# A change to a kernel

A Trainium2 kernel in raw Bass. Each change is traced through the code before it is run; then its result is given, and at the end why.

## The inputs

From the reference program:

~~~python
D_MODEL = 1024
BATCH = 1
SEQ = 1024
DEPTH = 1
GLA_HEADS = 4
GLA_DV = D_MODEL // GLA_HEADS
GLA_DK = GLA_DV // 2
GLA_RANK = 16
GLA_TAU = 16.0
GLA_CHUNK = 64
SWA_HD = 64
SWA_HEADS = D_MODEL // SWA_HD
SWA_KV_HEADS = 2
SWA_WINDOW = 128
ROPE_DIM = SWA_HD // 4
ROPE_THETA = 500000.0
D_FF = 2816
CONV_W = 3
N_BRANCH = 2
LN_EPS = 1e-5
RMS_EPS = 1e-6
ALPHA = (2.0 * DEPTH) ** 0.25
BETA = (8.0 * DEPTH) ** -0.25
N_MOD = 6
SPLITS = (
    GLA_HEADS * GLA_DK,
    GLA_HEADS * GLA_DK,
    GLA_HEADS * GLA_DV,
    GLA_HEADS * GLA_DV,
    GLA_RANK,
    SWA_HEADS * SWA_HD,
    SWA_KV_HEADS * SWA_HD,
    SWA_KV_HEADS * SWA_HD,
    N_BRANCH * D_MODEL,
)
D_IN = sum(SPLITS)
SPLIT_POINTS = tuple(int(v) for v in np.cumsum(SPLITS)[:-1])
_first_inputs = first_inputs
_narrow_inputs = first_inputs
DEPTH_2 = 2
GRID_W = 64
CTX_LEN = 256
N_EVEN = (DEPTH_2 + 1) // 2
N_ODD = DEPTH_2 // 2
NORM_EPS = 1e-6
ROPE_BASE = 10000.0
RET_HEADS = 8
RET_HD = 64
RWKV_HEADS = 8
def setup_inputs(seed=0):
    out = dict(first_inputs(seed))
    for name, value in second_inputs(seed + 1).items():
        if name != "x":
            out[name + "_2"] = value
    return out
def setup_inputs(seed=0):
    import zlib
    import numpy as np
    out = dict(_drawn_inputs(seed))
    spreads = {}
    factors = {}
    for name, (base, spread) in spreads.items():
        noise = np.random.default_rng([zlib.crc32(name.encode()), seed]).standard_normal(out[name].shape)
        drawn = base * np.exp(spread * noise) if base else spread * noise
        out[name] = __import__('jax').numpy.asarray(drawn.astype(out[name].dtype))
    for name, factor in factors.items():
        out[name] = (out[name] * factor).astype(out[name].dtype)
    return out
~~~

## The kernel

This version passes the check below. Parts that the changes do not touch are left out, as marked.

~~~python
import math
from collections import namedtuple
from contextlib import ExitStack, contextmanager
import numpy as np
import concourse.bass as bass
from concourse import mybir
F32 = mybir.dt.float32
I32 = mybir.dt.int32
U32 = mybir.dt.uint32
F32R = mybir.dt.float32r
ALU = mybir.AluOpType
ACT = mybir.ActivationFunctionType
AX_X = mybir.AxisListType.X
P = 128
D = 1024
KC = D // P
SEQ = 1024
NT = SEQ // P
CTX = 256
NTC = CTX // P
ALL = CTX + SEQ
NTA = ALL // P
D_FF = 2816
FC = D_FF // P
ALPHA = 2.0 ** 0.25
DMA = 16
# ... lines 27 to 30 left out
        def sb(label, shape, dt=F32):
            return mem.enter_context(nc.sbuf_tensor(f"{name}_{label}", shape, dt))
        def ps(label, shape=(P, 512), dt=F32):
            return mem.enter_context(nc.psum_tensor(f"{name}_{label}", list(shape), dt))
# ... lines 35 to 38 left out
def rows(start, n=P):
    return bass.ds(start, n)
def col_view(vec):
    return vec.rearrange("(k p) -> p k", p=P)
def ada_stage(nc, jobs):
    W = 512
    for n, (cs, w, b, out) in enumerate(jobs):
        M, N = len(cs), w.shape[1]
# ... lines 47 to 50 left out
            bias = sb("bias", [M, N])
# ... lines 52 to 107 left out
def gemm_stage(nc, name, hi, lo, kc, ntiles, w, out, width=512):
    N = w.shape[1]
# ... lines 110 to 119 left out
    with stage(nc, name, "w_even", "w_odd", "hi_done", "lo_done", "mm", "act_free", "dve_free", "out_even", "out_odd") as (block, s, sb, ps):
        w_buf = sb("w_buf", [P, 2, kc, width])
        w_hi = sb("w_hi", [P, 2, kc, width], F32R) if split else w_buf
        w_lo = sb("w_lo", [P, 2, kc, width], F32R) if split else None
        o_buf = sb("o_buf", [P, 2, ntiles, width])
        acc = [ps(f"acc{i}") for i in range(nb)]
        w_v = w.rearrange("(k p) n -> p k n", p=P)
        o_v = out.rearrange("(t p) n -> p t n", p=P)
        def strips(eng, body, behind=None):
# ... lines 129 to 150 left out
            def load(st, par, col, wd):
                if not isinstance(st, int) or st >= 2:
                    if split:
                        sp.wait_ge(s.lo_done, st - 1)
                    else:
                        sp.wait_ge(s.mm, (st - 1) * ntiles)
                sp.dma_start(w_buf[:, par, :, :wd], w_v[:, :, bass.ds(col, wd)]).then_inc((s.w_even, s.w_odd)[par], DMA)
# ... lines 158 to 176 left out
        def evacuate(eng, which, free):
            def body(st, par, col, wd):
                if not isinstance(st, int) or st >= 2:
                    eng.wait_ge(s.out_even if par == 0 else s.out_odd, (st - par) * (DMA // 2))
                for t in range(which, ntiles, 2):
                    bank = (par * ntiles + t) % nb
# ... lines 183 to 190 left out
        def _(act):
            act.sem_inc(s.act_free, nb // 2)
            def split_hi(st, par, col, wd):
                if split:
                    act.wait_ge((s.w_even, s.w_odd)[par], (st - par) * (DMA // 2) + DMA)
                    if not isinstance(st, int) or st >= 2:
                        act.wait_ge(s.mm, (st - 1) * ntiles)
                    act.activation(w_hi[:, par, :, :wd], w_buf[:, par, :, :wd], ACT.Copy).then_inc(s.hi_done, 1)
            strips(act, split_hi, evacuate(act, 0, s.act_free))
        @block.vector
        def _(dve):
            dve.sem_inc(s.dve_free, nb // 2)
            def split_lo(st, par, col, wd):
                if split:
                    dve.wait_ge(s.hi_done, st + 1)
                    dve.tensor_tensor(w_lo[:, par, :, :wd], w_buf[:, par, :, :wd], w_hi[:, par, :, :wd], ALU.subtract).then_inc(s.lo_done, 1)
            strips(dve, split_lo, evacuate(dve, 1, s.dve_free))
        @block.gpsimd
        def _(pool):
            def store(st, par, col, wd):
                pool.wait_ge(s.act_free, (st + 1) * half + nb // 2)
                pool.wait_ge(s.dve_free, (st + 1) * half + nb // 2)
                pool.dma_start(o_v[:, :, bass.ds(col, wd)], o_buf[:, par, :, :wd]).then_inc(
                    s.out_even if par == 0 else s.out_odd, DMA)
# ... lines 215 to 220 stand in the diff
    with stage(nc, name, "rows_in", "x_even", "x_odd", "r_even", "r_odd", "gated", "x_free", "chain", "xn", "turned", "ps_free", "var", "std", "kept_even", "kept_odd", "cols") as (block, s, sb, ps):
        x = sb("x", [P, 2, D])
        r = sb("r", [P, 2, D]) if res is not None else None
        gate_row = sb("gate_row", [P, D]) if res is not None else None
# ... lines 225 to 232 left out
        acc = [ps(f"acc{i}") for i in range(4)]
# ... lines 234 to 280 left out
            def store(i, par):
                if keeps:
                    pool.wait_ge(s.chain, 2 * i + par + 1)
                    pool.dma_start(keep[bass.ds(i * (2 * P) + par * P, P), :],
                                   (xn if final is not None else x)[:, par]).then_inc((s.kept_even, s.kept_odd)[par], DMA)
# ... lines 286 to 371 left out
C_Q, C_K, C_V, C_R, C_LR, C_QB, C_GA, C_GB = 0, 512, 1024, 2048, 3072, 3088, 4368, 5392
GH, GDK, GDV, CH = 4, 128, 256, 64
LN_END = (D // P) * P
def gla_tables():
    j, i = np.arange(P)[:, None], np.arange(P)[None, :]
    same = (j // CH) == (i // CH)
    prefix = (same & (j <= i)).astype(np.float32) / 16.0
# ... lines 379 to 387 stand in the diff
        blr = sb("blr", [1, 512])
        ones = sb("ones", [1, P])
# ... lines 390 to 398 left out
        e_cum = sb("e_cum", [P, 512])
# ... lines 400 to 409 left out
        sq = sb("sq", [P, GDV])
        ss = sb("ss", [P, GH])
# ... lines 412 to 417 stand in the diff
        pg = ps("pg", [P, 1024])
        po = ps("po", [P, GH, GDV])
        pl = ps("pl")
        @block.sync
        def _(sp):
            sp.dma_start(wlr[:], w_lr).then_inc(s.const, DMA)
            sp.dma_start(blr[:], b_lr.rearrange("(a n) -> a n", a=1)).then_inc(s.const, DMA)
            sp.dma_start(prefix[:], t_prefix).then_inc(s.const, DMA)
            sp.dma_start(suffix[:], t_suffix).then_inc(s.const, DMA)
            sp.dma_start(causal[:], t_causal).then_inc(s.const, DMA)
            for h in range(GH):
                sp.dma_start(g_row[:, h, :], norm_g.partition_broadcast(P)).then_inc(s.const, DMA)
            def load(i, par):
                if not isinstance(i, int):
                    sp.wait_ge(s.y, 2 * i + (par - 1))
# ... lines 433 to 438 stand in the diff
                load(i, 0)
# ... lines 440 to 448 stand in the diff
        @block.tensor
        def _(pe):
            pe.wait_ge(s.const, 9 * DMA)
            pe.wait_ge(s.init, 1)
            def turn(t, par):
                x = x_all[:, par]
                arrived(pe, t, par)
                pe.transpose(pl[:16, :P], x[:, C_LR:C_LR + 16], ident[:]).then_inc(s.lrT, 1)
                for h in range(GH):
                    pe.transpose(pq[:, h * P:(h + 1) * P], x[:, C_Q + h * P:C_Q + (h + 1) * P], ident[:])
                for h in range(GH):
                    op = pe.transpose(pk[:, h * P:(h + 1) * P], x[:, C_K + h * P:C_K + (h + 1) * P], ident[:])
                op.then_inc(s.turned, 1)
# ... lines 462 to 465 left out
            def attend(t, par, more):
# ... lines 467 to 504 left out
        def _(act):
# ... lines 506 to 508 left out
            def log_gate(t):
# ... lines 510 to 514 left out
                act.activation(za[:], za[:], ACT.Ln, bias=1.0).then_inc(s.ln1, 1)
            def body(t, par, more):
                act.wait_ge(s.gsum, t + 1)
                act.activation(e_cum[:], pg[:, :512], ACT.Exp)
                act.activation(e_suf[:], pg[:, 512:], ACT.Exp).then_inc(s.e_cum, 1)
                act.wait_ge(s.dmid, t + 1)
                act.activation(e_up[:], dmid[:], ACT.Exp)
                act.activation(e_dn[:], dmid[:], ACT.Exp, scale=-1.0).then_inc(s.e_mid, 1)
                if more:
                    low_rank(t + 1)
                arrived(act, t, par)
                if not isinstance(t, int) or t:
# ... lines 527 to 532 stand in the diff
                for h in range(GH):
                    act.activation(sq[:], po[:, h, :], ACT.Square, accum_out=ss[:, h:h + 1])
                    act.drain()
                act.sem_inc(s.sq, 1)
                act.wait_ge(s.var, t + 1)
                act.activation(rs[:], ss[:], ACT.Sqrt).then_inc(s.std, 1)
# ... lines 539 to 617 left out
SH, SHD, SKV = 16, 64, 2
NEG = -1.0e30
ROPE_F = 8
# ... lines 621 to 626 left out
def swa_tables():
# ... lines 628 to 630 left out
    mask = np.concatenate([prev, cur], 1).astype(np.float32)
    first = np.concatenate([np.full((P, P), NEG), cur], 1).astype(np.float32)
    freq = (500000.0 ** (-(np.arange(0, 16, 2, dtype=np.float32) / 16))).astype(np.float32)
    return mask, first, np.tile(freq, NT)[None, :]
def reduced_sine(dve, out, ang, turns, quarter):
# ... lines 636 to 645 left out
    dve.scalar_tensor_tensor(out, turns, -PI_3, out, ALU.mult, ALU.add)
    dve.drain()
    if quarter:
        dve.tensor_scalar(out, out, quarter * TWO_PI, None, ALU.add)
# ... lines 650 to 661 stand in the diff
        ang = sb("ang", [P, NT, ROPE_F])
        turns = sb("turns", [P, NT, ROPE_F])
# ... lines 664 to 670 stand in the diff
        qT = sb("qT", [P, 8, P])
        kT = sb("kT", [P, 2, 2, P])
        vv = sb("vv", [P, 2, P])
        sc = sb("sc", [P, 2, 4, 256])
# ... lines 675 to 842 stand in the diff
                dve.tensor_reduce(mx[:, hs].rearrange("p (b a) -> p a b", a=2), sc[:, g % 2].rearrange("p (a b) k -> p a b k", a=2), AX_X, ALU.max)
                dve.drain()
                dve.tensor_tensor(mx[:, hs], mx[:, hs], sink[:, hs], ALU.max)
                dve.drain()
                dve.tensor_scalar(nm[:, hs], mx[:, hs], -1.0, None, ALU.mult)
# ... lines 848 to 891 stand in the diff
        taps = sb("taps", [P, 4, 2 * FC])
        w_buf = sb("w_buf", [P, 2, KC, P])
        w_hi = sb("w_hi", [P, 2, 2, KC, P], F32R)
        w_lo = sb("w_lo", [P, 2, 2, KC, P], F32R)
        cv = sb("cv", [P, 2, SEQ])
        acc = [[ps(f"acc{i}{j}", [P, SEQ]) for j in range(2)] for i in range(2)]
        w_v = w_up.rearrange("(k p) n -> p k n", p=P)
        def strips(eng, body, behind):
# ... lines 900 to 938 left out
            def split_hi(j, par):
                act.wait_ge(s.w_in, j * (2 * DMA) + 2 * DMA)
                if not isinstance(j, int):
                    act.wait_ge(s.mm, (j - 1) * 2)
                act.activation(w_hi[:, par], w_buf[:], ACT.Copy).then_inc(s.hi_done, 1)
# ... lines 944 to 961 left out
            def split_lo(j, par):
                dve.wait_ge(s.hi_done, j + 1)
                dve.tensor_tensor(w_lo[:, par], w_buf[:], w_hi[:, par], ALU.subtract).then_inc(s.lo_done, 1)
# ... lines 965 to 978 left out
def turn_stage(nc, name, ident, parts, ntiles, hi, lo, gates=None):
# ... lines 980 to 984 left out
        acc = [ps(f"acc{i}") for i in range(4)]
# ... lines 986 to 988 left out
            def load(i, par):
                if not isinstance(i, int):
                    sp.wait_ge(s.turned, 4 * i + (2 * par - 2))
                t = rows(i * (2 * P) + par * P)
                for n in range(len(parts)):
                    sp.dma_start(x[:, par, n], parts[n][t, :]).then_inc((s.x_even, s.x_odd)[par], DMA)
                    if gates:
                        sp.dma_start(z[:, par, n], gates[n][t, :]).then_inc((s.x_even, s.x_odd)[par], DMA)
# ... lines 997 to 1037 left out
            def multiply(i, par):
                if gates:
                    dve.wait_ge(s.silu, 2 * i + par + 1)
                    dve.tensor_tensor(x[:, par], x[:, par], z[:, par], ALU.mult).then_inc(s.gated, 1)
# ... lines 1042 to 1056 left out
HN, HD = 8, 64
# ... lines 1058 to 1062 left out
    ang = np.concatenate([(t // 64).astype(np.float32)[:, None] * inv, (t % 64).astype(np.float32)[:, None] * inv], -1).astype(np.float32)
# ... lines 1064 to 1068 left out
    pos = np.arange(P, dtype=np.float32)
# ... lines 1070 to 1089 left out
        kv = sb("kv", [P, NTA, 2, 4, HD])
        run = sb("run", [P, 2, 2, 4, HD])
        qT = sb("qT", [P, 4, P])
        kT = sb("kT", [P, 4, P])
        qd = sb("qd", [P, 2, 2, 4, P])
        am = sb("am", [P, 2, 2, 4, P])
        sq = sb("sq", [P, HN, HD])
# ... lines 1097 to 1104 left out
        po = ps("po", [P, HN, HD])
        cur = sb("cur", [P, 2, 1024])
        st = sb("st", [P, 2, 2, 4, P])
# ... lines 1108 to 1140 left out
            def store(i, par):
                sp.wait_ge(s.y, 2 * i + par + 1)
                sp.dma_start(YB2[rows(i * (2 * P) + par * P), 0:512], y[:].rearrange("p h d -> p (h d)")).then_inc(s.stored, DMA)
# ... lines 1144 to 1346 left out
    before, behind = np.ones((P, NTA), np.float32), np.ones((P, NTA), np.float32)
    before[0, 0] = before[0, NTC] = 0.0
# ... lines 1349 to 1362 left out
        sq = sb("sq", [P, HN, HD])
# ... lines 1364 to 1370 left out
        pt = ps("pt", [P, 2, P])
        pl = [[ps(f"pl{i}{d}") for d in range(2)] for i in range(2)]
        def tiles(eng, body, ahead=None):
# ... lines 1374 to 1396 left out
            def load(i, par, which):
                for n in which:
                    off = (1, 0, 2)[n]
                    sp.dma_start(x[:, par, n], U2p[rows(i * (2 * P) + (par * P + off)), U_SHIFT:EVEN_IN]).then_inc(
                        (s.side_even, s.side_odd)[par] if n else (s.self_even, s.self_odd)[par], DMA)
# ... lines 1402 to 1430 left out
            def store(t, par, ahead):
                ahead()
                pool.wait_ge(s.k_done, t + 1)
                done = (s.stored_even, s.stored_odd)[par]
                pool.dma_start(PC[rows(t * P), 1024:1536], okk[:, par]).then_inc(done, DMA)
                pool.dma_start(PC[rows(t * P), 1536:], dots[:, par]).then_inc(done, DMA)
                pool.dma_start(PD[:, rows(t * P), :].rearrange("d p n -> p d n"), od[:, par].rearrange("p d a n -> p d (a n)")).then_inc(done, DMA)
# ... lines 1438 to 1531 left out
BASE = 16
# ... lines 1533 to 1536 left out
    sums = np.zeros((2, P, 3, P), np.float32)
# ... lines 1538 to 1542 left out
        before = (j < t) if d == 0 else (j > t)
# ... lines 1544 to 1569 left out
    def in_order(part):
        for at in range(-3, UNITS + 1):
            for what, ahead in PERIOD:
                n = at + ahead
                if 0 <= n < UNITS:
                    part(what, n, n // 2, n % 2)
# ... lines 1576 to 1588 left out
        sums = sb("sums", [P, 2, 3, P])
# ... lines 1590 to 1599 left out
        kT = sb("kT", [P, 4, P])
# ... lines 1601 to 1606 left out
        T = sb("T", [P, HN, P])
# ... lines 1608 to 1929 left out
        sq = sb("sq", [P, HN, HD])
        mean = sb("mean", [P, HN, 1])
        var = sb("var", [P, HN, 1])
# ... lines 1933 to 1964 left out
            def store(i, par):
                pool.wait_ge(s.y_done, 2 * i + par + 1)
                pool.dma_start(YB2[rows(i * (2 * P) + par * P), 512:1024], y[:, par]).then_inc((s.stored_even, s.stored_odd)[par], DMA)
# ... lines 1968 to 2026 left out
GRID_C, GRID_R = 64, 16
# ... lines 2028 to 2032 left out
    ang = (np.float32(2.0 * math.pi / SEQ) * np.arange(SEQ, dtype=np.float32)[:, None] * bands[None]).astype(np.float32)
# ... lines 2034 to 2043 left out
    before, behind = np.ones((P, NT), np.float32), np.ones((P, NT), np.float32)
    before[0, 0] = 0.0
# ... lines 2046 to 2060 left out
            def load(i, par):
                if not isinstance(i, int):
                    sp.wait_ge(s.y_done, 2 * i + (par - 1))
                for n in range(3):
                    sp.dma_start(x[:, par, n], U3p[rows(i * (2 * P) + (par * P + n)), 0:W]).then_inc((s.x_even, s.x_odd)[par], DMA)
# ... lines 2066 to 2113 left out
        ang = sb("ang", [64, SEQ])
        turns = sb("turns", [64, SEQ])
        arg = sb("arg", [64, SEQ])
# ... lines 2117 to 2203 left out
        acc = [[[ps(f"acc{i}{n}{r}") for r in range(2)] for n in range(2)] for i in range(2)]
# ... lines 2205 to 2267 left out
        acc = [[[ps(f"acc{i}{n}{r}") for r in range(2)] for n in range(2)] for i in range(2)]
# ... lines 2269 to 2377 left out
    lo = np.clip(q - WIN_C // 2, 0, GRID_C - WIN_C)
# ... lines 2379 to 2392 left out
        pt = ps("pt")
        acc = ps("acc")
# ... lines 2395 to 2421 left out
def na_stage(nc, ident, U3, KV3, BIAS, NA):
    NR = 2 * WIN_R - 1
    WK = WIN_R * GRID_C
    NK = WK + CTX
    NP_ = NK // P
    HP = HN // 2
# ... lines 2428 to 2432 left out
        kT = sb("kT", [P, HP * ALL])
        qT = sb("qT", [P, HP * SEQ + GRID_C])
        vc = sb("vc", [P, NTC, 512])
        vl = sb("vl", [P, 2 * NT, 512])
        bias = sb("bias", [P, HP * NR, GRID_C])
        qbd = sb("qbd", [P, 2, P])
        sc = sb("sc", [P, 2, NK])
        mx = sb("mx", [P, 2])
        sm = sb("sm", [P, 4])
        pT = sb("pT", [P, 2, NP_, P])
        y = sb("y", [P, NU, HD])
        pS = [ps(f"pS{i}", [P, 1024]) for i in range(2)]
# ... lines 2445 to 2602 left out
def tables():
    prefix, suffix, causal = gla_tables()
    mask, first, freq = swa_tables()
    rope, dist, q_pos, k_pos = retention_tables()
    sums, ends, pairs, level, eye16 = rwkv_tables()
# ... lines 2608 to 2631 left out
def split_pair(nc, name, tokens):
    with nc.sbuf_tensor(f"{name}_hi", [P, KC, tokens], F32R) as hi, nc.sbuf_tensor(f"{name}_lo", [P, KC, tokens], F32R) as lo:
        yield hi, lo
def program(nc, T):
    def scratch(name, *shape):
        return nc.dram_tensor(name, shape, F32, kind="Internal").ap()
# ... lines 2638 to 2644 stand in the diff
    PC, PD = scratch("PC", ALL, 3 * 512 + HN), scratch("PD", 2, ALL, 3 * 512)
    RW = scratch("RW", 2, ALL, 512)
    AD = [scratch(f"AD{d}", HN * NB * (BASE * P + BASE)) for d in range(2)]
    TD = [[scratch(f"TD{d}{k}", HN * NB * (BASE * P + BASE)) for k in range(2)] for d in range(2)]
# ... lines 2649 to 2660 left out
    with nc.sbuf_tensor("ident", [P, P], F32) as ident:
        start_stage(nc, ident, T["t_eye"], (U2p, U3p))
        ada_stage(nc, [([T["c"][0]], T["w_ada"][0], T["b_ada"][0], mod1)]
                  + [([T["c_2"][0], T["c_ctx_2"]], T["ada_w_2"][n], T["ada_b_2"][n], mod2[n]) for n in range(2)])
        with split_pair(nc, "h1", SEQ) as (hi, lo):
# ... lines 2666 to 2674 stand in the diff
        with nc.sbuf_tensor("fT", [P, FC, SEQ], F32) as fT:
            with split_pair(nc, "h2", SEQ) as (hi, lo):
                hT = fT[:, 0:KC, :]
# ... lines 2678 to 2722 left out
    arrays, T = {}, {}
# ... lines 2724 to 2726 left out
        T[name] = nc.dram_tensor(f"in_{name}", a.shape, mybir.dt.from_np(a.dtype), kind="ExternalInput").ap()
# ... lines 2728 to 2731 left out
~~~

## The check

Each version is built for the chip and then run in the instruction-level simulator with its race detector on. The run must end, and the outputs must be finite and agree with the reference within bounds. A version can fail by a data race, a semaphore race, a deadlock, NaN or inf, wrong values, a read of memory that it has not written, or a refusal by the build. The simulator fills memory that was never written with NaN and refuses most reads of bytes that still belong to an earlier tile. The race detector takes semaphore waits and drains, with what follows from them, as order. Queue order serves between TensorE's matmuls and transposes, except in the row-tile case below; on another engine it does not order a compute instruction's write after an earlier compute instruction's read, whatever the distance. It also counts as data races, when nothing orders them, two engines on one PSUM bank and 32-partition quadrant, reads included; two matmuls from different row tiles of one tiling mode into one bank and quadrant; and two Pool instructions in which different Q7 cores both read or both write the same 16 partitions, the cores being counted from each operand's start partition. A wait on an engine's compute instruction covers its earlier compute instructions. Most reads of SBUF or PSUM bytes last written under another tensor's name are refused, padding included.

## Change 1, to the kernel above

~~~diff
--- before.py
+++ after.py
@@ -215,6 +215,80 @@
             strips(pool, store)
             pool.wait_ge(s.out_even, DMA * ((total + 1) // 2))
             pool.wait_ge(s.out_odd, DMA * (total // 2))
+RAW = 4
+OUT = 4
+G_SIGNALS = ("g_hi", "g_lo", "g_mm", "g_act", "g_dve") + tuple(f"g_raw{i}" for i in range(RAW)) + tuple(f"g_out{i}" for i in range(OUT))
+def cut(start, stop, parts):
+    wd = -(-(stop - start) // parts // 4) * 4
+    return [(c, min(wd, stop - c)) for c in range(start, stop, wd)]
+def gemm_units(s, sb, ps, hi, lo, nt, w, out, strips):
+    width = max(wd for _, wd in strips)
+    raw = sb("g_raw", [P, RAW, width])
+    w_hi = sb("g_whi", [P, 2, KC, width], F32R)
+    w_lo = sb("g_wlo", [P, 2, KC, width], F32R)
+    o = sb("g_o", [P, OUT, width])
+    acc = [ps(f"g_acc{i}") for i in range(2)]
+    raw_in = (s.g_raw0, s.g_raw1, s.g_raw2, s.g_raw3)
+    stored = (s.g_out0, s.g_out1, s.g_out2, s.g_out3)
+    w_v = w.rearrange("(k p) n -> p k n", p=P)
+    chunks, units = len(strips) * KC, len(strips) * nt
+    def load(eng, c):
+        if c < chunks:
+            col, wd = strips[c // KC]
+            if c >= RAW:
+                eng.wait_ge(s.g_lo, c - RAW + 1)
+            eng.dma_start(raw[:, c % RAW, :wd], w_v[:, c % KC, col:col + wd]).then_inc(raw_in[c % RAW], DMA)
+    def split_hi(act, c):
+        st, k = c // KC, c % KC
+        if c < chunks:
+            wd = strips[st][1]
+            act.wait_ge(raw_in[c % RAW], (c // RAW + 1) * DMA)
+            if st >= 2 and k == 0:
+                act.wait_ge(s.g_mm, (st - 1) * nt)
+            act.activation(w_hi[:, st % 2, k, :wd], raw[:, c % RAW, :wd], ACT.Copy).then_inc(s.g_hi, 1)
+    def split_lo(dve, c):
+        st, k = c // KC, c % KC
+        if c < chunks:
+            wd = strips[st][1]
+            dve.wait_ge(s.g_hi, c + 1)
+            dve.tensor_tensor(w_lo[:, st % 2, k, :wd], raw[:, c % RAW, :wd], w_hi[:, st % 2, k, :wd], ALU.subtract).then_inc(s.g_lo, 1)
+    def multiply(pe, u):
+        st, t = u // nt, u % nt
+        wd, bank, tt = strips[st][1], acc[u % 2], slice(t * P, (t + 1) * P)
+        if t == 0:
+            pe.wait_ge(s.g_lo, (st + 1) * KC)
+        if u >= 2:
+            pe.wait_ge((s.g_act, s.g_dve)[u % 2], u // 2)
+        for k in range(KC):
+            pe.matmul(bank[:, :wd], hi[:, k, tt], w_hi[:, st % 2, k, :wd], start=k == 0, stop=False)
+            pe.matmul(bank[:, :wd], hi[:, k, tt], w_lo[:, st % 2, k, :wd], start=False, stop=False)
+            op = pe.matmul(bank[:, :wd], lo[:, k, tt], w_hi[:, st % 2, k, :wd], start=False, stop=k == KC - 1)
+        op.then_inc(s.g_mm, 1)
+    def freed(eng, u):
+        eng.wait_ge(s.g_mm, u + 1)
+        if u >= OUT:
+            eng.wait_ge(stored[u % OUT], u // OUT * DMA)
+    def evacuate_act(act, u):
+        if u % 2 == 0:
+            freed(act, u)
+            wd = strips[u // nt][1]
+            act.activation(o[:, u % OUT, :wd], acc[0][:, :wd], ACT.Copy).then_inc(s.g_act, 1)
+    def evacuate_dve(dve, u):
+        if u % 2 == 1:
+            freed(dve, u)
+            wd = strips[u // nt][1]
+            dve.tensor_copy(o[:, u % OUT, :wd], acc[1][:, :wd]).then_inc(s.g_dve, 1)
+    def store(eng, u):
+        col, wd = strips[u // nt]
+        eng.wait_ge((s.g_act, s.g_dve)[u % 2], u // 2 + 1)
+        eng.dma_start(out[rows(u % nt * P), col:col + wd], o[:, u % OUT, :wd]).then_inc(stored[u % OUT], DMA)
+    def landed(eng, u):
+        eng.wait_ge(stored[u % OUT], (u // OUT + 1) * DMA)
+    def all_landed(eng):
+        for u in range(units - OUT, units):
+            landed(eng, u)
+    return namedtuple("Units", "units load split_hi split_lo multiply evacuate_act evacuate_dve store landed all_landed")(
+        units, load, split_hi, split_lo, multiply, evacuate_act, evacuate_dve, store, landed, all_landed)
 def norm_stage(nc, name, ident, src, row0, ntiles, hT, tok0, norm=None, scale=None, shift=None, weight=None,
                res=None, gate=None, alpha=1.0, affine=None, keep=None, final=None, res_row0=0):
     eps2 = 1e-5 if norm == "ln" else 1e-6
@@ -379,9 +453,9 @@
     suffix = (same & (j > i)).astype(np.float32) / 16.0
     causal = np.tile((same & (j <= i)).astype(np.uint32), (1, GH))
     return prefix, suffix, causal
-def gla_stage(nc, ident, P1, w_lr, b_lr, norm_g, t_prefix, t_suffix, t_causal, YA):
+def gla_stage(nc, ident, P1, w_lr, b_lr, norm_g, t_prefix, t_suffix, t_causal, YB, Y1):
     with stage(nc, "gla", "const", "init", "x_even", "x_odd", "lrT", "lrT_c", "z", "abs", "ln1", "g", "turned", "gsum", "dmid",
-               "e_cum", "e_mid", "gla_ops", "scoresT", "masked", "kv", "state", "o_done", "sq", "var", "std", "e_gate", "y", "stored") as (block, s, sb, ps):
+               "e_cum", "e_mid", "gla_ops", "scoresT", "masked", "kv", "state", "o_done", "sq", "var", "std", "e_gate", "gb_even", "gb_odd", "b_gate", "b_free", "y", "stored") as (block, s, sb, ps):
         x_all = sb("x_all", [P, 2, C_QB])
         ga = sb("ga", [P, 2, D])
         wlr = sb("wlr", [16, 512])
@@ -412,6 +486,8 @@
         rs = sb("rs", [P, GH])
         eg = sb("eg", [P, 2, D])
         y = sb("y", [P, GH, GDV])
+        gb = sb("gb", [P, 2, D])
+        yb = sb("yb", [P, 2, D])
         pz = ps("pz")
         pq = ps("pq")
         pk = ps("pk")
@@ -433,6 +509,10 @@
                 tile = rows(i * (2 * P) + par * P)
                 sp.dma_start(x_all[:, par], P1[tile, 0:C_QB]).then_inc((s.x_even, s.x_odd)[par], DMA)
                 sp.dma_start(ga[:, par], P1[tile, C_GA:C_GB]).then_inc((s.x_even, s.x_odd)[par], DMA)
+                if not isinstance(i, int):
+                    sp.wait_ge(s.b_free, 2 * i + (par - 1))
+                sp.dma_start(gb[:, par], P1[tile, C_GB:C_GB + D]).then_inc((s.gb_even, s.gb_odd)[par], DMA)
+                sp.dma_start(yb[:, par], YB[tile, :]).then_inc((s.gb_even, s.gb_odd)[par], DMA)
             load(0, 0)
             load(0, 1)
             with sp.Fori(1, NT // 2) as i:
@@ -440,9 +520,18 @@
                 load(i, 1)
         @block.gpsimd
         def _(pool):
-            with pool.Fori(0, NT) as i:
-                pool.wait_ge(s.y, i + 1)
-                pool.dma_start(YA[rows(i * P), :], y[:].rearrange("p h v -> p (h v)")).then_inc(s.stored, DMA)
+            with pool.Fori(0, NT // 2) as i:
+                for par in range(2):
+                    t = 2 * i + par
+                    pool.wait_ge(s.b_gate, t + 1)
+                    pool.tensor_tensor(yb[:, par], yb[:, par], gb[:, par], ALU.mult)
+                    pool.drain()
+                    pool.wait_ge(s.y, t + 1)
+                    yf = y[:].rearrange("p h v -> p (h v)")
+                    pool.tensor_tensor(yf, yf, yb[:, par], ALU.add)
+                    pool.drain()
+                    pool.sem_inc(s.b_free, 1)
+                    pool.dma_start(Y1[rows(i * (2 * P) + par * P), :], yf).then_inc(s.stored, DMA)
             pool.wait_ge(s.stored, NT * DMA)
         def arrived(eng, t, par):
             eng.wait_ge((s.x_even, s.x_odd)[par], (t - par) * DMA + 2 * DMA)
@@ -527,6 +616,8 @@
                     act.wait_ge(s.y, t)
                 act.activation(eg[:, 0], x_all[:, par, C_R:C_R + D], ACT.Sigmoid)
                 act.activation(eg[:, 1], ga[:, par], ACT.Sigmoid).then_inc(s.e_gate, 1)
+                act.wait_ge((s.gb_even, s.gb_odd)[par], (t - par) * DMA + 2 * DMA)
+                act.activation(gb[:, par], gb[:, par], ACT.Sigmoid).then_inc(s.b_gate, 1)
                 if more:
                     log_gate(t + 1)
                 act.wait_ge(s.o_done, t + 1)
@@ -650,12 +741,16 @@
         dve.drain()
     dve.tensor_scalar(out, out, PI_LIM, -PI_LIM, ALU.min, ALU.max)
     dve.drain()
-def swa_stage(nc, ident, P1, pos, sinks, t_mask, t_first, t_freq, YA, Y1):
-    with stage(nc, "swa", "const", "init", "arg", "table", "x_even", "x_odd", "g_even", "g_odd", "roped", "turned", "qkT", "scores", "s_done", "s_free",
-               "neg_max", "probs", "p_turned", "p_copied", "p_free", "pv", "e_gate", "y", "stored") as (block, s, sb, ps):
+QB_STRIPS = 3
+IN_STRIPS = cut(C_QB, C_GA, QB_STRIPS) + cut(C_GA, C_GB + D, 4) + cut(0, C_QB, 7)
+SWA_STEPS = 11
+SWA_FROM = QB_STRIPS * NT
+def in_swa_stage(nc, ident, hi, lo, w_in, P1, pos, sinks, t_mask, t_first, t_freq, YB):
+    with stage(nc, "g_in", "const", "init", "arg", "table", "x_even", "x_odd", "roped", "turned", "qkT", "scores", "s_free",
+               "neg_max", "probs", "p_turned", "p_copied", "pv", "y", "stored", *G_SIGNALS) as (block, s, sb, ps):
+        G = 4
+        gemm = gemm_units(s, sb, ps, hi, lo, NT, w_in, P1, IN_STRIPS)
         x = sb("x", [P, 2, 1280])
-        gb = sb("gb", [P, 2, D])
-        ya = sb("ya", [P, 2, D])
         pos_i = sb("pos_i", [P, NT], I32)
         pos_f = sb("pos_f", [P, NT, 1])
         freq = sb("freq", [P, NT, ROPE_F])
@@ -664,7 +759,7 @@
         arg = sb("arg", [P, 2, NT, 1, ROPE_F])
         cs = sb("cs", [P, 2, NT, 1, ROPE_F])
         mask = sb("mask", [P, 1, 256])
-        mask_even = sb("mask_even", [P, 1, 256])
+        mask_first = sb("mask_first", [P, 1, 256])
         sink = sb("sink", [P, SH])
         rope = sb("rope", [P, 4, 18, ROPE_F])
         kdup = sb("kdup", [P, 2, 2, SHD])
@@ -675,168 +770,191 @@
         mx = sb("mx", [P, SH])
         nm = sb("nm", [P, SH])
         dsink = sb("dsink", [P, SH])
-        esink = sb("esink", [P, 2, SH])
-        sums = sb("sums", [P, 2, SH])
+        esink = sb("esink", [P, SH])
+        sums = sb("sums", [P, SH])
         rden = sb("rden", [P, SH, 1])
         pT = sb("pT", [P, 2, 8, P])
-        eg = sb("eg", [P, D])
         y = sb("y", [P, SH, SHD])
         pt = ps("pt", [P, 8, P])
-        pS = [ps(f"pS{i}", [P, 4, 256]) for i in range(2)]
+        pS = ps("pS", [P, 4, 256])
         po = ps("po", [P, SH, SHD])
-        G = 4
+        def in_order(unit, step):
+            for u in range(gemm.units):
+                unit(u)
+                v = u - SWA_FROM
+                if 0 <= v < NT * SWA_STEPS:
+                    step(v // SWA_STEPS, v % SWA_STEPS)
         @block.sync
         def _(sp):
-            sp.dma_start(pos_i[:], pos.rearrange("(t p) -> p t", p=P), allow_slow_non_contiguous=True).then_inc(s.const, DMA)
-            sp.dma_start(freq[:], t_freq[0].partition_broadcast(P).rearrange("p (t f) -> p t f", f=ROPE_F)).then_inc(s.const, DMA)
-            sp.dma_start(mask[:, 0], t_mask).then_inc(s.const, DMA)
-            sp.dma_start(mask_even[:, 0], t_first).then_inc(s.const, DMA)
-            sp.dma_start(sink[:], sinks.partition_broadcast(P)).then_inc(s.const, DMA)
-            def load(i, par):
-                tile = rows(i * (2 * P) + par * P)
-                if not isinstance(i, int):
-                    sp.wait_ge(s.qkT, 2 * i + (par - 1))
-                sp.dma_start(x[:, par], P1[tile, C_QB:C_GA]).then_inc((s.x_even, s.x_odd)[par], DMA)
-                if not isinstance(i, int):
-                    sp.wait_ge(s.y, 2 * i + (par - 1))
-                sp.dma_start(gb[:, par], P1[tile, C_GB:C_GB + D]).then_inc((s.g_even, s.g_odd)[par], DMA)
-                sp.dma_start(ya[:, par], YA[tile, :]).then_inc((s.g_even, s.g_odd)[par], DMA)
-            load(0, 0)
-            load(0, 1)
-            with sp.Fori(1, NT // 2) as i:
-                load(i, 0)
-                load(i, 1)
+            def load_x(t):
+                if t >= 2:
+                    sp.wait_ge(s.qkT, t - 1)
+                for st in range(QB_STRIPS):
+                    gemm.landed(sp, st * NT + t)
+                sp.dma_start(x[:, t % 2], P1[rows(t * P), C_QB:C_GA]).then_inc((s.x_even, s.x_odd)[t % 2], DMA)
+            def unit(u):
+                gemm.load(sp, u + KC + RAW)
+                if u == SWA_FROM - 4:
+                    load_x(0)
+            def step(t, n):
+                if t == 0 and n == 0:
+                    load_x(1)
+                if n == 1 and t + 2 < NT:
+                    load_x(t + 2)
+            for c in range(KC + RAW):
+                gemm.load(sp, c)
+            in_order(unit, step)
         @block.gpsimd
         def _(pool):
-            with pool.Fori(0, NT) as i:
-                pool.wait_ge(s.y, i + 1)
-                pool.dma_start(Y1[rows(i * P), :], y[:].rearrange("p h d -> p (h d)")).then_inc(s.stored, DMA)
+            pool.dma_start(pos_i[:], pos.rearrange("(t p) -> p t", p=P), allow_slow_non_contiguous=True).then_inc(s.const, DMA)
+            pool.dma_start(freq[:], t_freq[0].partition_broadcast(P).rearrange("p (t f) -> p t f", f=ROPE_F)).then_inc(s.const, DMA)
+            pool.dma_start(mask[:, 0], t_mask).then_inc(s.const, DMA)
+            pool.dma_start(mask_first[:, 0], t_first).then_inc(s.const, DMA)
+            pool.dma_start(sink[:], sinks.partition_broadcast(P)).then_inc(s.const, DMA)
+            def unit(u):
+                gemm.store(pool, u)
+            def step(t, n):
+                if n == SWA_STEPS - 1:
+                    pool.wait_ge(s.y, t + 1)
+                    pool.dma_start(YB[rows(t * P), :], y[:].rearrange("p h d -> p (h d)")).then_inc(s.stored, DMA)
+            in_order(unit, step)
             pool.wait_ge(s.stored, NT * DMA)
+            gemm.all_landed(pool)
         @block.tensor
         def _(pe):
-            pe.wait_ge(s.init, 1)
-            def turn(t, par):
-                pe.wait_ge(s.roped, t + 1)
-                if not isinstance(t, int) or t:
-                    pe.wait_ge(s.p_copied, t * G)
-                for c in range(8):
-                    pe.transpose(pt[:, c, :], x[:, par, c * P:(c + 1) * P], ident[:])
-                for c in range(2):
-                    op = pe.transpose(pS[1][:, c, :P], kdup[:, c].rearrange("p a d -> p (a d)"), ident[:])
-                op.then_inc(s.turned, 1)
-            def score(t, par, g):
-                pe.wait_ge(s.s_free, t * G + g + 1)
+            def score(t, g):
+                if t or g:
+                    pe.wait_ge(s.s_free, t * G + g)
                 for h in range(4):
                     hd, base, slot = 4 * g + h, (h % 2) * SHD, (h % 2) * 2 + h // 2
-                    for side, kp in ((0, 1 - par), (1, par)):
-                        op = pe.matmul(pS[g % 2][:, slot, side * P:(side + 1) * P], qT[base:base + SHD, hd // 2, :],
+                    for side, kp in ((0, 1 - t % 2), (1, t % 2)):
+                        op = pe.matmul(pS[:, slot, side * P:(side + 1) * P], qT[base:base + SHD, hd // 2, :],
                                        kT[base:base + SHD, kp, hd // 8, :], start=True, stop=True)
                 op.then_inc(s.scores, 1)
-            def attend(t, par):
-                pe.wait_ge(s.qkT, t + 1)
-                score(t, par, 0)
-                score(t, par, 1)
-                for q in range(G):
-                    pe.wait_ge(s.probs, t * G + q + 1)
-                    if q:
-                        pe.wait_ge(s.p_copied, t * G + q)
+            def turn_p(t, q):
+                pe.wait_ge(s.probs, t * G + q + 1)
+                if q:
+                    pe.wait_ge(s.p_copied, t * G + q)
+                for c in range(8):
+                    op = pe.transpose(pt[:, c, :], sc[:, q % 2, c // 2, (c % 2) * P:(c % 2 + 1) * P], ident[:])
+                op.then_inc(s.p_turned, 1)
+            def weigh(t, q):
+                pe.wait_ge(s.p_copied, t * G + q + 1)
+                if q == 0 and t:
+                    pe.wait_ge(s.y, t)
+                for h in range(4):
+                    hd = 4 * q + h
+                    kv, slot = hd // 8, (h % 2) * 2 + h // 2
+                    pe.matmul(po[:, hd, :], pT[:, q % 2, 2 * slot, :], vv[:, 1 - t % 2, kv * SHD:(kv + 1) * SHD], start=True, stop=False)
+                    op = pe.matmul(po[:, hd, :], pT[:, q % 2, 2 * slot + 1, :], vv[:, t % 2, kv * SHD:(kv + 1) * SHD], start=False, stop=True)
+                op.then_inc(s.pv, 1)
+            def step(t, n):
+                if n == 0:
+                    pe.wait_ge(s.roped, t + 1)
+                    if t:
+                        pe.wait_ge(s.p_copied, t * G)
+                        pe.wait_ge(s.s_free, t * G)
                     for c in range(8):
-                        op = pe.transpose(pt[:, c, :], sc[:, q % 2, c // 2, (c % 2) * P:(c % 2 + 1) * P], ident[:])
-                    op.then_inc(s.p_turned, 1)
-                    if q + 2 < G:
-                        score(t, par, q + 2)
-                    pe.wait_ge(s.p_copied, t * G + q + 1)
-                    if q == 0:
-                        if not isinstance(t, int) or t:
-                            pe.wait_ge(s.y, t)
-                    for h in range(4):
-                        hd = 4 * q + h
-                        kv = hd // 8
-                        slot = (h % 2) * 2 + h // 2
-                        pe.matmul(po[:, hd, :], pT[:, q % 2, 2 * slot, :], vv[:, 1 - par, kv * SHD:(kv + 1) * SHD], start=True, stop=False)
-                        op = pe.matmul(po[:, hd, :], pT[:, q % 2, 2 * slot + 1, :], vv[:, par, kv * SHD:(kv + 1) * SHD], start=False, stop=True)
-                    op.then_inc(s.pv, 1)
-            turn(0, 0)
-            attend(0, 0)
-            turn(1, 1)
-            attend(1, 1)
-            with pe.Fori(1, NT // 2) as i:
-                for par in range(2):
-                    turn(2 * i + par, par)
-                    attend(2 * i + par, par)
+                        pe.transpose(pt[:, c, :], x[:, t % 2, c * P:(c + 1) * P], ident[:])
+                    for c in range(2):
+                        op = pe.transpose(pS[:, c, :P], kdup[:, c].rearrange("p a d -> p (a d)"), ident[:])
+                    op.then_inc(s.turned, 1)
+                if n == 1:
+                    pe.wait_ge(s.qkT, t + 1)
+                    score(t, 0)
+                if n == 2:
+                    score(t, 1)
+                if n in (3, 5, 7, 9):
+                    turn_p(t, (n - 3) // 2)
+                if n in (4, 6, 8, 10):
+                    weigh(t, (n - 4) // 2)
+                if n in (4, 6):
+                    score(t, n // 2)
+            def unit(u):
+                if u == 0:
+                    pe.wait_ge(s.init, 1)
+                gemm.multiply(pe, u)
+            in_order(unit, step)
         @block.scalar
         def _(act):
-            act.wait_ge(s.arg, 1)
-            act.activation(cs[:], arg[:], ACT.Sin).then_inc(s.table, 1)
-            with act.Fori(0, NT // 2) as i:
-                for par in range(2):
-                    t = 2 * i + par
+            def expose(t, g):
+                act.wait_ge(s.neg_max, t * G + g + 1)
+                if t and g == 0:
+                    act.wait_ge(s.y, t)
+                for h in range(4):
+                    hd, slot = 4 * g + h, (h % 2) * 2 + h // 2
+                    act.activation(sc[:, g % 2, slot, :], sc[:, g % 2, slot, :], ACT.Exp, bias=nm[:, hd:hd + 1], accum_out=sums[:, hd:hd + 1])
+                act.activation(esink[:, 4 * g:4 * g + 4], dsink[:, 4 * g:4 * g + 4], ACT.Exp)
+                act.drain()
+                act.sem_inc(s.probs, 1)
+            def copy_p(t, q):
+                act.wait_ge(s.p_turned, t * G + q + 1)
+                if t or q >= 2:
+                    act.wait_ge(s.pv, t * G + q - 1)
+                act.activation(pT[:, q % 2], pt[:], ACT.Copy).then_inc(s.p_copied, 1)
+            def step(t, n):
+                if n == 0:
                     act.wait_ge(s.turned, t + 1)
-                    act.activation(vv[:, par, :], x[:, par, D + P:D + 2 * P], ACT.Copy)
+                    if t:
+                        act.wait_ge(s.pv, t * G)
+                    act.activation(vv[:, t % 2, :], x[:, t % 2, D + P:D + 2 * P], ACT.Copy)
                     act.activation(qT[:], pt[:], ACT.Copy)
-                    act.activation(kT[:, par], pS[1][:, 0:2, :P], ACT.Copy)
+                    act.activation(kT[:, t % 2], pS[:, 0:2, :P], ACT.Copy)
                     act.drain()
                     act.sem_inc(s.qkT, 1)
-                    for g in range(G + 1):
-                        if g:
-                            q = g - 1
-                            act.wait_ge(s.p_turned, t * G + q + 1)
-                            if q >= 2:
-                                act.wait_ge(s.pv, t * G + q - 1)
-                            act.activation(pT[:, q % 2], pt[:], ACT.Copy).then_inc(s.p_copied, 1)
-                        if g < G:
-                            act.wait_ge(s.neg_max, t * G + g + 1)
-                            for h in range(4):
-                                hd, slot = 4 * g + h, (h % 2) * 2 + h // 2
-                                act.activation(sc[:, g % 2, slot, :], sc[:, g % 2, slot, :], ACT.Exp, bias=nm[:, hd:hd + 1], accum_out=sums[:, par, hd:hd + 1])
-                            act.activation(esink[:, par, 4 * g:4 * g + 4], dsink[:, 4 * g:4 * g + 4], ACT.Exp)
-                            act.drain()
-                            act.sem_inc(s.probs, 1)
-                    act.wait_ge((s.g_even, s.g_odd)[par], (i + 1) * (2 * DMA))
-                    act.wait_ge(s.y, t)
-                    act.activation(eg[:], gb[:, par], ACT.Sigmoid).then_inc(s.e_gate, 1)
+                if n in (3, 5, 7, 9):
+                    copy_p(t, (n - 3) // 2)
+                if n in (2, 3, 5, 7):
+                    expose(t, (0, 1, 1, 2, 2, 2, 3, 3)[n] - (n == 2))
+            def unit(u):
+                if u == SWA_FROM - 2:
+                    act.wait_ge(s.arg, 1)
+                    act.activation(cs[:], arg[:], ACT.Sin).then_inc(s.table, 1)
+                gemm.split_hi(act, u + KC)
+                gemm.evacuate_act(act, u)
+            for c in range(KC):
+                gemm.split_hi(act, c)
+            in_order(unit, step)
         @block.vector
         def _(dve):
             dve.memset(kT[:], 0.0)
             dve.memset(vv[:], 0.0)
             dve.drain()
             dve.sem_inc(s.init, 1)
-            dve.sem_inc(s.s_free, 2)
-            dve.wait_ge(s.const, 5 * DMA)
-            dve.tensor_copy(pos_f[:, :, 0], pos_i[:])
-            dve.drain()
-            dve.tensor_tensor(ang[:], freq[:], pos_f[:].broadcast_to([P, NT, ROPE_F]), ALU.mult)
-            dve.drain()
-            reduced_sine(dve, arg[:, 0, :, 0, :], ang[:], turns[:], 0.25)
-            reduced_sine(dve, arg[:, 1, :, 0, :], ang[:], turns[:], 0.0)
-            dve.sem_inc(s.arg, 1)
-            dve.wait_ge(s.table, 1)
-            def rope_block(t, par):
-                dve.wait_ge((s.x_even, s.x_odd)[par], (t - par) * (DMA // 2) + DMA)
+            def angles():
+                dve.wait_ge(s.const, 5 * DMA)
+                dve.tensor_copy(pos_f[:, :, 0], pos_i[:])
+                dve.drain()
+                dve.tensor_tensor(ang[:], freq[:], pos_f[:].broadcast_to([P, NT, ROPE_F]), ALU.mult)
+                dve.drain()
+                reduced_sine(dve, arg[:, 0, :, 0, :], ang[:], turns[:], 0.25)
+                reduced_sine(dve, arg[:, 1, :, 0, :], ang[:], turns[:], 0.0)
+                dve.sem_inc(s.arg, 1)
+            def rope_block(t):
+                par = t % 2
+                dve.wait_ge((s.x_even, s.x_odd)[par], (t // 2 + 1) * DMA)
                 heads = x[:, par, :18 * SHD].rearrange("p (h d) -> p h d", d=SHD)
                 a, b = heads[:, :, 0:ROPE_F], heads[:, :, ROPE_F:2 * ROPE_F]
-                cos, sin = (cs[:, c, bass.ds(t, 1), 0, :].broadcast_to([P, 18, ROPE_F]) for c in range(2))
+                cos, sin = (cs[:, c, t:t + 1, 0, :].broadcast_to([P, 18, ROPE_F]) for c in range(2))
                 for n, (u, w) in enumerate(((a, cos), (b, sin), (b, cos), (a, sin))):
                     dve.tensor_tensor(rope[:, n], u, w, ALU.mult)
                 dve.drain()
                 dve.tensor_tensor(a, rope[:, 0], rope[:, 1], ALU.subtract)
                 dve.tensor_tensor(b, rope[:, 2], rope[:, 3], ALU.add)
                 dve.drain()
-                if not isinstance(t, int) or t:
+                if t:
                     dve.wait_ge(s.turned, t)
                 for c in range(2):
                     for r in range(2):
                         dve.tensor_copy(kdup[:, c, r, :], x[:, par, D + c * SHD:D + (c + 1) * SHD])
                 dve.drain()
                 dve.sem_inc(s.roped, 1)
-            def scores(t, par, g):
+            def scores(t, g):
                 dve.wait_ge(s.scores, t * G + g + 1)
-                if g >= 2:
+                if t or g >= 2:
                     dve.wait_ge(s.p_turned, t * G + g - 1)
-                elif not isinstance(t, int) or t:
-                    dve.wait_ge(s.p_turned, t * G + g - 1)
-                mk = (mask_even if par == 0 else mask)[:].broadcast_to([P, 4, 256])
-                dve.scalar_tensor_tensor(sc[:, g % 2], pS[g % 2][:], SHD ** -0.5, mk, ALU.mult, ALU.add)
+                mk = (mask if t else mask_first)[:].broadcast_to([P, 4, 256])
+                dve.scalar_tensor_tensor(sc[:, g % 2], pS[:], SHD ** -0.5, mk, ALU.mult, ALU.add)
                 dve.drain()
                 dve.sem_inc(s.s_free, 1)
                 hs = slice(4 * g, 4 * g + 4)
@@ -848,44 +966,35 @@
                 dve.tensor_tensor(dsink[:, hs], sink[:, hs], mx[:, hs], ALU.subtract)
                 dve.drain()
                 dve.sem_inc(s.neg_max, 1)
-            def output(t, par):
-                dve.wait_ge(s.e_gate, t + 1)
-                dve.tensor_tensor(rden[:, :, 0], sums[:, par], esink[:, par], ALU.add)
-                dve.drain()
-                dve.reciprocal(rden[:], rden[:])
-                dve.drain()
-                dve.wait_ge(s.pv, t * G + G)
-                if not isinstance(t, int) or t:
-                    dve.wait_ge(s.stored, t * DMA)
-                dve.tensor_tensor(y[:], po[:], rden[:].broadcast_to([P, SH, SHD]), ALU.mult)
-                dve.drain()
-                yf = y[:].rearrange("p h d -> p (h d)")
-                dve.tensor_tensor(yf, yf, eg[:], ALU.mult)
-                dve.drain()
-                dve.wait_ge((s.g_even, s.g_odd)[par], (t - par) * DMA + 2 * DMA)
-                dve.tensor_tensor(yf, yf, ya[:, par], ALU.add)
-                dve.drain()
-                dve.sem_inc(s.y, 1)
-            def block_step(t, par, before=True, behind=True):
-                scores(t, par, 0)
-                if before:
-                    output(t - 1, 1 - par)
-                scores(t, par, 1)
-                scores(t, par, 2)
-                scores(t, par, 3)
-                if behind:
-                    rope_block(t + 1, 1 - par)
-            rope_block(0, 0)
-            block_step(0, 0, before=False)
-            dve.tensor_copy(mask_even[:], mask[:])
-            dve.drain()
-            block_step(1, 1)
-            with dve.Fori(1, NT // 2 - 1) as i:
-                for par in range(2):
-                    block_step(2 * i + par, par)
-            block_step(NT - 2, 0)
-            block_step(NT - 1, 1, behind=False)
-            output(NT - 1, 1)
+            def step(t, n):
+                if n in (1, 2):
+                    scores(t, n - 1)
+                if n in (4, 6):
+                    scores(t, n // 2)
+                if n == 8 and t + 1 < NT:
+                    rope_block(t + 1)
+                if n == SWA_STEPS - 1:
+                    dve.tensor_tensor(rden[:, :, 0], sums[:], esink[:], ALU.add)
+                    dve.drain()
+                    dve.reciprocal(rden[:], rden[:])
+                    dve.drain()
+                    dve.wait_ge(s.pv, t * G + G)
+                    if t:
+                        dve.wait_ge(s.stored, t * DMA)
+                    dve.tensor_tensor(y[:], po[:], rden[:].broadcast_to([P, SH, SHD]), ALU.mult)
+                    dve.drain()
+                    dve.sem_inc(s.y, 1)
+            def unit(u):
+                if u == KC:
+                    angles()
+                if u == SWA_FROM - 1:
+                    dve.wait_ge(s.table, 1)
+                    rope_block(0)
+                gemm.split_lo(dve, u + KC)
+                gemm.evacuate_dve(dve, u)
+            for c in range(KC):
+                gemm.split_lo(dve, c)
+            in_order(unit, step)
 def ffn_up_stage(nc, ident, hi, lo, w_up, conv_w, conv_b, fT):
     with stage(nc, "up", "taps_in", "taps_T", "taps", "w_in", "hi_done", "lo_done", "mm", "act_c", "conv", "gelu", "ps_free") as (block, s, sb, ps):
         raw = sb("raw", [2 * FC, 4, P])
@@ -2638,7 +2747,7 @@
     mod1 = scratch("mod1", 1, 6 * D)
     mod2 = scratch("mod2", 2, 2, 3 * D)
     P1 = scratch("P1", SEQ, T["w_in"].shape[2])
-    YA, Y1, O1, X1, D1, X2 = (scratch(n, SEQ, D) for n in ("YA", "Y1", "O1", "X1", "D1", "X2"))
+    YB, Y1, O1, X1, D1, X2 = (scratch(n, SEQ, D) for n in ("YB", "Y1", "O1", "X1", "D1", "X2"))
     U2p = scratch("U2p", ALL + 2, EVEN_IN)
     U2 = U2p[1:ALL + 1, :]
     YB2, O2 = scratch("YB2", ALL, D), scratch("O2", ALL, D)
@@ -2666,9 +2775,8 @@
             with nc.sbuf_tensor("h1T", [P, KC, SEQ], F32) as hT:
                 norm_stage(nc, "n1", ident, x, 0, NT, hT, 0, norm="ln", scale=part1(1), shift=part1(0))
                 split_stage(nc, "h1s", hT, hi, lo, KC)
-            gemm_stage(nc, "g_in", hi, lo, KC, NT, T["w_in"][0], P1)
-        gla_stage(nc, ident, P1, T["gla_w_lr"][0], T["gla_b_lr"][0], T["gla_norm_g"][0], T["t_prefix"], T["t_suffix"], T["t_causal"], YA)
-        swa_stage(nc, ident, P1, T["positions"][0], T["swa_sinks"][0], T["t_mask"], T["t_first"], T["t_freq"], YA, Y1)
+            in_swa_stage(nc, ident, hi, lo, T["w_in"][0], P1, T["positions"][0], T["swa_sinks"][0], T["t_mask"], T["t_first"], T["t_freq"], YB)
+        gla_stage(nc, ident, P1, T["gla_w_lr"][0], T["gla_b_lr"][0], T["gla_norm_g"][0], T["t_prefix"], T["t_suffix"], T["t_causal"], YB, Y1)
         with split_pair(nc, "y1", SEQ) as (hi, lo):
             turn_stage(nc, "turn1", ident, [Y1], NT, hi, lo)
             gemm_stage(nc, "g_o", hi, lo, KC, NT, T["w_o"][0], O1)
~~~

### Trace

1. Hunks in order.
   - Hunk 1 adds `cut` and `gemm_units`: raw 4 slots, `g_whi`/`g_wlo` 2 slots, `g_o` 4 slots, 2 PSUM banks, 13 semaphores.
   - Hunks 2 to 6, `gla_stage`: adds `gb`, `yb`, and semaphores `gb_even`, `gb_odd`, `b_gate`, `b_free`; Pool now combines and stores `Y1`.
   - Hunks 7 to 10: `swa_stage` becomes `in_swa_stage`, interleaving 11 attention steps per tile with gemm units, on a single `pS`.
   - Last hunks: `YB` replaces `YA`, and the two stages swap order.

2. Strips and counts. C_QB..C_GA is 1280 wide, cut in 3: 428, 428, 424. C_GA..C_GB+D is 2048, cut in 4: 512 each. 0..3088 is cut in 7: six of 444, then 424. That gives 14 strips over 6416 columns, which equals D_IN. `chunks` = 14*8 = 112 and `units` = 112. `SWA_FROM` = 24, and 8*11 = 88 steps occupy u = 24..111, so every step is run.

3. Space. PSUM: `g_acc` 2 banks, `pt` 2, `pS` 2, `po` 2, exactly 8. SBUF: hi/lo take 64 KiB, raw 8, w_hi 32, w_lo 32, o 8. Attention tensors: x 10, sc 8, pT 8, qT 4, y 4, kT 2, masks 2, rope 2.25, plus a few more. The total is near 190 KiB against about 208 usable. It fits.

4. Can a gemm chunk overwrite a raw slot too early? `load` waits `g_lo >= c - RAW + 1`; for c=4 that is 1, so chunk 0 has been split low, which itself waited on `g_hi >= 1`. Both readers are finished. Each `g_raw` semaphore has one DMA in flight, so the wait `(c // RAW + 1) * DMA` is exact.

5. Weight slots: chunk 16 (st=2, k=0) waits `g_mm >= 8`, meaning units 0..7 have finished with slot 0. DVE's low write follows `g_hi`, so it inherits that wait. Banks: unit 2 waits `g_act >= 1`, unit 3 waits `g_dve >= 1`. Output slots: unit 4 waits `stored[0] >= 16`. The unit pipeline on its own advances: at u, ACT and DVE split chunk u+8, SP loads chunk u+12 after `g_lo >= u+9`.

6. Start of attention. SP's `load_x(0)` at u=20 waits for units 0, 8 and 16 to land, the three strips of row tile 0; this covers the DRAM read of `P1`. DVE's `angles()` at u=8 waits for five const DMAs issued first on Pool. ACT at u=22 waits `s.arg` and makes `cs`; DVE at u=23 waits `s.table` and runs `rope_block(0)`, with `x_even >= 16` supplied by `load_x(0)`. No cycle exists up to here.

7. Tile 0, steps 0 to 2. u=24: PE waits `roped >= 1`, transposes into `pt` and `pS`; ACT waits `turned >= 1`, copies and raises `qkT`. u=25: PE `score(0,0)`; DVE `scores(0,0)` raises `s_free` to 1 and `neg_max` to 1. u=26: PE `score(0,1)` waits `s_free >= 1`; DVE `scores(0,1)` brings `neg_max` to 2. `pS` is shared, but DVE's read is drained before `s_free`, and ACT's read precedes `qkT`, for which PE waits. These are ordered.

8. Which group does ACT expose at each step? The line is `expose(t, (0, 1, 1, 2, 2, 2, 3, 3)[n] - (n == 2))` for n in (2, 3, 5, 7). By index: [0]=0, [1]=1, [2]=1, [3]=2, [4]=2, [5]=2, [6]=3, [7]=3. So n=2 gives 1-1 = 0, n=3 gives 2, n=5 gives 2, n=7 gives 3. Group 1 is never exposed, while group 2 is called twice. Is n=3 perhaps harmless, only late?

9. Follow ACT at u=27, step (0,3). `unit(27)` has run `split_hi(act, 35)`, so `g_hi` reaches 36; 27 is odd, so ACT evacuates nothing. Then `copy_p(0,0)` waits `p_turned >= 1`, which PE gives at its own u=27 after `probs >= 1`. Then `expose(0,2)` waits `neg_max >= 0*4 + 2 + 1` = 3.

10. Who raises `neg_max` to 3? Only DVE's `scores` increments it: after (0,0) and (0,1) it is 2, and the third comes from `scores(t, n // 2)` at n=4, that is u=28. DVE's step at n=3 does nothing. In `in_order`, `unit(u)` precedes `step`, so at u=28 DVE first runs `gemm.split_lo(dve, 36)`. Chunk 36 is below 112, so it executes `dve.wait_ge(s.g_hi, 37)`.

11. Who raises `g_hi` to 37? ACT's `split_hi(act, 36)`, in its `unit(28)`, queued behind the blocked `expose(0,2)`. Thus ACT waits for `neg_max` 3 from DVE, and DVE waits for `g_hi` 37 from ACT. Neither semaphore has another incrementer, and each engine's stream issues in order. The cycle does not depend on timing.

12. Can PE or SP unlock it? PE reaches u=28 and can run `weigh(0,0)` and `score(0,2)` with `s_free >= 2`, but these two raise only `pv` and `scores`; DVE is stopped before its wait on `scores`. SP's load of chunk 40 waits `g_lo >= 37`, also stuck. No exit.

13. Remaining places. `namedtuple` gets 10 fields and 10 values. In GLA, `load` waits `b_free >= t - 1` before refilling `gb`/`yb`, matching Pool's increment for t-2; ACT's wait on `gb_even` at 2*DMA per trip covers both DMAs before `b_gate`. Pool touches only SBUF and drains before its DMA. The DVE wait on `stored` before rewriting `y` is in left-out lines. These are reached only after the stuck stage.

14. Before u=27, could a race be met? `init` orders the zeroing of `kT` and `vv` before PE, and through `turned` before ACT's writes; the rope products are drained before the in-place update of `x`; `kdup` is drained before `roped`; `sc` passes through `neg_max` and `probs` with drains. None was found. The forecast is a certain hang in the first attention tile, with the mis-indexed group tuple as cause.

Verdict before the run: it deadlocks (chance of passing: 2 in 100).

### Result

The version deadlocked.

~~~text
DeadlockException: Deadlock detected!
simulate(): machine quiescent with 15 timeline(s) still parked — deadlock:
  Core 0: ACT waits for DVE, DVE waits for ACT.
  The program has branches, so an instruction said to be still to come may never run.
  Core 0: ACT is stuck at I-5369 (Activation, kernel.py:886): g_in_neg_max (Sem111) is 2 and must be >= 3. DVE I-6258 (Drain, just before kernel.py:254) would add 1, but comes 10 instructions after I-6246, where DVE is stuck; 29 more instructions would add to it.
  Core 0: DVE is stuck at I-6246 (TensorTensor, kernel.py:254): g_in_g_hi (Sem118) is 36 and must be >= 37. ACT I-5377 (Activation, kernel.py:248) would add 1, but comes 6 instructions after I-5369, where ACT is stuck; 75 more instructions would add to it.
  Core 0: PE is stuck at I-2226 (EventSemaphore, just before kernel.py:839): g
~~~

## Trying a fix

Step 8 names the slip. ACT's stop at `g_in_neg_max` 2, needing 3, is the wrong group of step 9; DVE's stop at `g_in_g_hi` 36, needing 37, is step 10's `split_lo`. The message is cut at PE. Steps 2, 3, 5, 7 must expose groups 0, 1, 2, 3.

~~~diff
--- before.py
+++ after.py
@@ -906,5 +906,5 @@
                     copy_p(t, (n - 3) // 2)
                 if n in (2, 3, 5, 7):
-                    expose(t, (0, 1, 1, 2, 2, 2, 3, 3)[n] - (n == 2))
+                    expose(t, (n - 1) // 2)
             def unit(u):
                 if u == SWA_FROM - 2:
~~~

`(n - 1) // 2` gives 0, 1, 2, 3. DVE raises `neg_max` for them at steps 1, 2, 4, 6, never later than ACT needs, and each `probs` precedes its `copy_p`. The new reach is the risk: DVE reads `sums` at step 10 with no direct `probs` wait. `g_hi` orders tiles 0 to 6, and `g_mm` 112 orders tile 7. The changed GLA stage, with left-out lines, also runs for the first time. Space and counts are unchanged. Chance of passing: 88 in 100.

The patched version passed the check.

The run confirms that groups 0 to 3 at steps 2, 3, 5 and 7 clear the deadlock, and that the attention tiles and the changed GLA stage then pass together; the patched version was not run on a chip. The patch cures the fault, adds no waits and keeps the interleaving. DVE's read of `sums` at step 10 still rests on `g_hi` and `g_mm`. No hunk was proven alone.

## Why change 1 failed

The deciding rule comes from the code and the message: each engine takes its stream in order, and two streams each wait for an increment queued behind the other's wait. Before the change, ACT took the group from its own loop, `for g in range(G + 1)`, and no gemm wait stood between DVE's groups. The Trainium skill, in its page on debugging hangs, lists unsatisfiable semaphore waits as a cause of kernel hangs, so a chip would hang too (not run).

The trace in hindsight. The forecast was right. Steps 8 to 11 decided it, and they hold: the evaluated groups, then the two waits, which the message prints for the same two engines. Step 12 rightly found no exit: PE's next blocked point by the code is `turn_p(0, 1)`, which needs `probs` >= 2, likely the PE line that the message cuts off. Step 13 left DVE's wait on `stored` in the gla stage to unprinted lines. The run of the patched version settles that doubt, for the simulator only. The first run had already borne out steps 3 and 14: the version built, and it ran to the deadlock without a race report.

To carry over. When a loop is flattened into numbered steps per engine, evaluate every index expression at each step. Then check that the other engine can reach the step that makes each awaited increment without needing, directly or through a third engine, an increment that this engine makes only after its own wait.
